# A change to a kernel

A Trainium2 kernel in raw Bass. Each change is traced through the code before it is run; then its result is given, and at the end why.

## The inputs

From the reference program:

~~~python
D_MODEL = 1024
BATCH = 1
SEQ = 256
DEPTH = 1
DEC_BATCH = 1
DEC_SEQ = 64
PAST_LEN = 128
CHUNK = 64
A_HEADS = 8
A_DK = 128
A_DV = 128
D_A = A_HEADS * A_DK
D_B = D_MODEL // 2
CONV_K = 31
N_EXPERTS = 16
N_GROUPS = 4
EXP_PER_GROUP = N_EXPERTS // N_GROUPS
TOP_K = 2
D_FF = D_MODEL
MASK_SCORE = -1.0e4
N_IN = 4 * D_A + 2 * D_B + 2 * D_MODEL
SPLITS = [D_A, 2 * D_A, 3 * D_A, 4 * D_A, 4 * D_A + D_B, 4 * D_A + 2 * D_B,
          4 * D_A + 2 * D_B + D_MODEL]
DN_ALPHA = (2 * DEPTH) ** 0.25
DN_BETA = (8 * DEPTH) ** -0.25
LN_EPS = 1e-5
kernel_name = "hgrn2_conformer_gated_moe_stream_step"
_drawn_inputs = setup_inputs
def setup_inputs(seed: int = 0) -> dict:
    key = jax.random.key(seed)
    ks = jax.random.split(key, 32)
    n = lambda i, s: jax.random.normal(ks[i], s, jnp.float32)
    return {
        "x_prompt": n(0, (BATCH, SEQ, D_MODEL)),
        "x_sample": n(1, (DEC_BATCH, DEC_SEQ, D_MODEL)),
        "state_hgrn": 0.3 * n(2, (DEPTH, DEC_BATCH, A_HEADS, A_DK, A_DV)),
        "state_conv": 0.5 * n(3, (DEPTH, DEC_BATCH, CONV_K - 1, D_B)),
        "ln_in_g": 1.0 + 0.05 * n(4, (D_MODEL,)),
        "ln_in_b": 0.05 * n(5, (D_MODEL,)),
        "w_in": n(6, (DEPTH, D_MODEL, N_IN)) * D_MODEL ** -0.5,
        "lb_logits": 0.5 * n(7, (DEPTH, D_A)),
        "hg_norm_g": 1.0 + 0.05 * n(8, (DEPTH, A_DV)),
        "w_o_a": n(9, (DEPTH, D_A, D_MODEL)) * (D_A ** -0.5 * DN_BETA),
        "conv_w": n(10, (DEPTH, CONV_K, D_B)) * CONV_K ** -0.5,
        "conv_b": 0.02 * n(11, (DEPTH, D_B)),
        "cn_g": 1.0 + 0.05 * n(12, (DEPTH, D_B)),
        "cn_b": 0.05 * n(13, (DEPTH, D_B)),
        "w_o_b": n(14, (DEPTH, D_B, D_MODEL)) * (D_B ** -0.5 * DN_BETA),
        "w_out": n(15, (DEPTH, D_MODEL, D_MODEL)) * (D_MODEL ** -0.5 * DN_BETA),
        "ln1_g": 1.0 + 0.05 * n(16, (DEPTH, D_MODEL)),
        "ln1_b": 0.05 * n(17, (DEPTH, D_MODEL)),
        "w_router": n(18, (D_MODEL, N_EXPERTS)) * D_MODEL ** -0.5,
        "router_bias": 0.01 * n(19, (N_EXPERTS,)),
        "w_gate_e": n(20, (DEPTH, N_EXPERTS, D_MODEL, D_FF)) * D_MODEL ** -0.5,
        "w_up_e": n(21, (DEPTH, N_EXPERTS, D_MODEL, D_FF)) * D_MODEL ** -0.5,
        "w_down_e": n(22, (DEPTH, N_EXPERTS, D_FF, D_MODEL)) * (D_FF ** -0.5 * DN_BETA),
        "ln2_g": 1.0 + 0.05 * n(23, (DEPTH, D_MODEL)),
        "ln2_b": 0.05 * n(24, (DEPTH, D_MODEL)),
    }
def setup_inputs(seed=0):
    import zlib
    import numpy as np
    out = dict(_drawn_inputs(seed))
    spreads = {}
    factors = {'state_hgrn': 6.875, 'hg_norm_g': 4.051, 'conv_b': 4.279, 'cn_g': 4.054, 'cn_b': 3.331}
    for name, (base, spread) in spreads.items():
        noise = np.random.default_rng([zlib.crc32(name.encode()), seed]).standard_normal(out[name].shape)
        drawn = base * np.exp(spread * noise) if base else spread * noise
        out[name] = __import__('jax').numpy.asarray(drawn.astype(out[name].dtype))
    for name, factor in factors.items():
        out[name] = (out[name] * factor).astype(out[name].dtype)
    return out
~~~

## The kernel

This version passes the check below. Parts that the changes do not touch are left out, as marked.

~~~python
from contextlib import ExitStack
import concourse.bass as bass
from concourse import mybir
F32 = mybir.dt.float32
F32R = mybir.dt.float32r
BF16 = mybir.dt.bfloat16
I32 = mybir.dt.int32
ALU = mybir.AluOpType
ACT = mybir.ActivationFunctionType
AX_X = mybir.AxisListType.X
P = 128
D = 1024
KT = D // P
SEQ, DEC = 256, 64
T = SEQ + DEC
HEADS = 8
DB = 512
CT = DB // P
TAPS = 31
HALO = TAPS - 1
UW = HALO + SEQ + HALO + DEC
CW = UW - HALO
NE = 16
GR = 4
CAP = 64
# ... lines 26 to 31 stand in the diff
MASK_SCORE = -1.0e4
TILES = [(0, 128), (128, 128), (256, 64)]
LV = [64, 32, 16, 8, 4, 2, 1]
XO = [0] + [256 + i * T for i in range(6)]
XW = 256 + 6 * T
COFF = {"ident": 0, "reset": 128, "tri": 128 + T, "i64": 256 + T, "i16": 320 + T, "i4": 336 + T}
CWID = 340 + T
Q0, F0, V0, G0, UA0, UB0, GA0, GB0 = 0, D, 2 * D, 3 * D, 4 * D, 4 * D + DB, 5 * D, 6 * D
# ... lines 40 to 44 left out
    for t0, _ in TILES:
# ... lines 46 to 57 left out
class Chain:
    def __init__(self, eng, sem, per=0):
        self.eng, self.sem, self.per, self.base, self.n = eng, sem, per, 0, 0
    def turn(self, i):
        self.base, self.n = (i * self.per if self.per else 0), 0
    def __call__(self, ins):
        self.n += 1
        ins.then_inc(self.sem, 1)
        self.eng.wait_ge(self.sem, self.base + self.n)
    def end(self):
        assert self.n == self.per, (self.n, self.per)
def signal(eng, ins, sem, value):
    ins.then_inc(sem, 1)
    eng.wait_ge(sem, value)
def build(nc, a, o):
    with ExitStack() as ctx:
        def sb(name, shape, dt=F32):
            return ctx.enter_context(nc.sbuf_tensor(name, shape, dt))
        def sem(name):
            return ctx.enter_context(nc.semaphore(name))
        with ExitStack() as early:
            x_at, w_at = 8 * D, 16 * D
# ... lines 80 to 85 stand in the diff
        ones = ones_t[:, :]
        xT = sb("xT", [P, KT, T])
        mid = sb("mid", [P, KT * T + CT * CW + 4 * P])
        oT = mid[:, 0:KT * T].rearrange("p (k n) -> p k n", k=KT)
# ... lines 90 to 96 left out
        stats = sb("stats", [P, 3, 2, 6])
        mv = sb("mv", [P, 3, 2])
# ... lines 99 to 103 left out
        ps = ctx.enter_context(nc.psum_tensor("ps", [P, 8, 512], F32))
# ... lines 105 to 111 left out
        ident = cst[:, 0:P]
# ... lines 113 to 129 left out
        X = [ring[:, 0, b].rearrange("p k n -> p (k n)")[:, 0:XW] for b in range(2)]
# ... lines 131 to 134 left out
        sgb = sgbf.rearrange("p (k n) -> p k n", k=KT)
        sgt = sgtf.rearrange("p (b n) -> p b n", b=2)
        t12 = t12f.rearrange("p (b n) -> p b n", b=2)
# ... lines 138 to 142 left out
        g2 = mid[:, 3 * D:4 * D]
        x1T = xT
        b2, yaccf, wrt, rb, L16, S16, Z16, M16, N16, O1, O2, GT16, PS6, G3, G4, rt, cur, cnt, cnti, eXT0, ehs, eh, ehT, eos, ePm, eGm, eGT = carve(
            0, D, 3 * D, KT * NE, NE, *[48] * 8, 72, 24, 24, 144, 18, 20, 4, KT * P, D, D, KT * P, D, 384, 384, 384)
        yacc = yaccf.rearrange("p (t n) -> p t n", t=3)
        eXT = [v.rearrange("p (k n) -> p k n", k=KT) for v in (eXT0, xT[:, :, :].rearrange("p k n -> p (k n)")[:, 0:KT * P])]
        ehT = ehT.rearrange("p (k n) -> p k n", k=KT)
        ePm, eGm, eGT = (v.rearrange("p (t n) -> p t n", t=3) for v in (ePm, eGm, eGT))
        wrt = wrt.rearrange("p (k n) -> p k n", k=KT)
        L16, S16, Z16, M16, N16, O1, O2, GT16 = (v.rearrange("p (t n) -> p t n", t=3) for v in (L16, S16, Z16, M16, N16, O1, O2, GT16))
        PS6 = PS6.rearrange("p (m s) -> p m s", s=6)
        G3 = G3.rearrange("p (t g) -> p t g", t=6)
        G4 = G4.rearrange("p (t g) -> p t g", t=6)
        rt = rt.rearrange("p (w t n) -> p w t n", w=3, t=3)
        cur = cur.rearrange("p (w t e) -> p w t e", w=3, t=3)
        flag = cnti[:, 0:1].bitcast(I32)
        const_in, mask_in, rows_in, hrows_in, gb0_in = (sem(n) for n in ("const_in", "mask_in", "rows_in", "hrows_in", "gb0_in"))
        x_in = [sem(f"x_in{t}") for t in range(3)]
        setup_done, dve_step, act_step = sem("setup_done"), sem("dve_step"), sem("act_step")
        var0, rstd0, x0_ready, x0T_done, x0T_sb = (sem(n) for n in ("var0", "rstd0", "x0_ready", "x0T_done", "x0T_sb"))
        rowsT_done, params_ready = sem("rowsT_done"), sem("params_ready")
        wu_in = [sem(f"wu_in{c}") for c in range(CT)]
        u_done, sgu_ready, u_ready, conv_done, conv_step = (sem(n) for n in ("u_done", "sgu_ready", "u_ready", "conv_done", "conv_step"))
        xh_ready, xl_ready, whi_ready, wlo_ready, uhi_ready, ulo_ready, thi_ready, tlo_ready = (
# ... lines 167 to 173 stand in the diff
                 "eb_ready kde_ready xr_ready xk_ready a_done am_ready as_ready qeb_ready kdec_ready kT_done kT_sb s_done sa_sb o_done "
                 "osq_ready rms_done rstd_ready rstd_exp o_out so_ready so_stored hc_dve hp_dve hc_act hp_act hc_pool hp_pool ho_dve v_sb round")
        h = {n: sem(n) for n in names.split()}
        tailT_done, tail_sb, tail_stored = sem("tailT_done"), sem("tail_sb"), sem("tail_stored")
        cmean_done, cdiff_ready, csq_ready, cvar_done, crs_ready, cz_ready, cn_ready = (
            sem(n) for n in ("cmean_done", "cdiff_ready", "csq_ready", "cvar_done", "crs_ready", "cz_ready", "cn_ready"))
        wt_in = [sem(f"wt_in{b}") for b in range(2)]
        t_done, sgt_ready, m_ready = sem("t_done"), sem("sgt_ready"), sem("m_ready")
        wo_in = sem("wo_in")
# ... lines 183 to 195 stand in the diff
            return tiles[bass.ds(c, 1)].rearrange("o p n -> (o p) n")
        def flat(v):
            return v.rearrange("p k n -> p (k n)")
        su = ring[:, 3].rearrange("p b k n -> p (b k n)").rearrange("p (c s k n) -> p c s k n", c=CT, s=2, k=KT)
# ... lines 200 to 202 left out
        rf = ring[:, :, :, :, :].rearrange("p g b k n -> p (g b k n)")
        SLOT, PC = 8 * D, D
        xhF, xh = parts(split_x, 0, KT * T)
        _, xl = parts(split_x, KT * T, KT * T)
        whF, wh = parts(split_w, 0, 3 * PC)
        _, wl = parts(split_w, 3 * PC, 3 * PC)
# ... lines 209 to 224 left out
        def _(sp):
# ... lines 226 to 229 left out
            sp.dma_start(gb0[:, 0, :], bcast(a["ln_in_g"], D)).then_inc(gb0_in, 16)
            sp.dma_start(gb0[:, 1, :], bcast(a["ln_in_b"], D)).then_inc(gb0_in, 16)
# ... lines 232 to 240 left out
            def load_u(c):
                sp.dma_start(flat(su[:, c, 0]), cols(UA0, c)).then_inc(wu_in[c], 16)
                sp.dma_start(flat(su[:, c, 1]), cols(UB0, c)).then_inc(wu_in[c], 16)
            def load_head(i, b):
                c = 2 * i + b
                for s, first in enumerate((F0, Q0, G0, V0)):
                    sp.dma_start(flat(sh[:, b, s]), cols(first, c)).then_inc(wh_in[b], 16)
            def load_state(i, b):
                sp.dma_start(hSst[:, b, :], a["state_hgrn"][0, 0, bass.ds(2 * i + b, 1)].rearrange("o p n -> (o p) n")).then_inc(st_in[b], 16)
            def load_gates(i, b):
                c = 2 * i + b
                sp.dma_start(flat(stl[:, b, 0:8]), cols(GA0, c)).then_inc(wg_in[b], 16)
                sp.dma_start(flat(stl[:, b, 8:16]), cols(GB0, c)).then_inc(wg_in[b], 16)
            def load_oa(i, b):
                c = 2 * i + b
                sp.dma_start(flat(stl[:, b, 16:24]), column(w_oa_c, c)).then_inc(wt_in[b], 16)
# ... lines 257 to 284 left out
            sp.dma_start(flat(so), w_out_k).then_inc(wo_in, 16)
            sp.wait_ge(cvar_done, 1)
            sp.dma_start(gb1[:, 0, :], bcast(a["ln1_g"][0], D)).then_inc(gb1_in, 16)
            sp.dma_start(gb1[:, 1, :], bcast(a["ln1_b"][0], D)).then_inc(gb1_in, 16)
            sp.wait_ge(cn_ready, 8)
# ... lines 290 to 324 stand in the diff
                return pe.matmul(out, lhsT, rhs, start=start, stop=stop)
            pe.wait_ge(const_in, 16)
            pe.wait_ge(rows_in, 80)
            pe.wait_ge(hrows_in, 32)
            pe.wait_ge(setup_done, 1)
            for c in range(CT):
                pe.transpose(ps[:, 7, c * 64:c * 64 + 64], rows_a[0:64, c * P:c * P + P], ident[0:64, 0:64])
            pe.transpose(ps[:, 7, 256:265], hrows_a[0:9, :], ident[0:9, 0:9]).then_inc(rowsT_done, 1)
            def to_features(src, ready, done, copied, banks):
                for t, (_, n) in enumerate(TILES):
                    pe.wait_ge(ready, t + 1)
                    for hf in range(2):
                        bank = banks[2 * t + hf]
                        if bank in banks[:2 * t + hf]:
                            pe.wait_ge(copied, banks.index(bank) + 1)
                        for k in range(4):
                            last = pe.transpose(ps[:, bank, k * P:k * P + n], src[0:n, t, (4 * hf + k) * P:(4 * hf + k + 1) * P], ident[0:n, 0:n])
                        last.then_inc(done, 1)
            to_features(x0, x0_ready, x0T_done, x0T_sb, X0_BANKS)
            def project(bank, hi, lo):
                for k in range(KT):
                    for j, (w, x) in enumerate(((hi, xhk), (lo, xhk), (hi, xlk))):
                        last = mm(ps[:, bank, 0:T], w[:, k * P:k * P + P], x[:, k, :], k == 0 and j == 0, k == KT - 1 and j == 2)
# ... lines 348 to 367 left out
            def cur_v(i, b, first):
# ... lines 369 to 371 left out
                for t, (t0, n) in enumerate(TILES):
                    for k in range(KT):
                        last = mm(ps[0:n, 3, t * P:t * P + P], xT[:, k, t0:t0 + n], sh[:, b, 3, k, :], k == 0, k == KT - 1)
                last.then_inc(h["v_done"], 1)
            def levels(i, b, t, first):
                t0, n = TILES[t]
# ... lines 378 to 382 left out
                for lv in range(8):
# ... lines 384 to 391 left out
                    last = mm(ps[0:n, 4 + lv // 4, (lv % 4) * P:(lv % 4) * P + n], lo, ro, True, True)
                last.then_inc(h["a_done"], 1)
            def prev_kT(i, b, first):
# ... lines 395 to 397 left out
                for t, (t0, n) in enumerate(TILES):
                    last = pe.transpose(ps[0:n, 7, t * P:t * P + P], hkde[:, t0:t0 + n], ident)
                last.then_inc(h["kT_done"], 1)
            def prev_states(i, b):
# ... lines 402 to 404 left out
                for t, (t0, n) in enumerate(TILES):
                    last = mm(ps[:, 7, t * P:t * P + P], hkT[0:n, t, :], hV[0:n, t, :], True, True)
                last.then_inc(h["s_done"], 1)
            def prev_out(i, b, first):
# ... lines 409 to 420 left out
                mm(ps[:, 6, 256:320], hV[0:64, 2, :], hAS[0:64, 2, 0:64], False, True).then_inc(h["o_done"], 1)
            def rms(i, b):
# ... lines 423 to 425 left out
                mm(ps[:, 2, 0:T], ones, hosq, True, True).then_inc(h["rms_done"], 1)
# ... lines 427 to 472 left out
            mm(ps[:, 4, 0:T], ones, hosq, True, True).then_inc(h["rms_done"], 1)
# ... lines 474 to 482 left out
            def tail(i, b, first):
# ... lines 484 to 489 left out
                for k in range(KT):
                    last = mm(ps[:, 3 * b + 2, 0:T], stl[:, b, 16 + k, :], oT[:, k, :], k == 0, k == KT - 1)
                last.then_inc(t_done, 1)
# ... lines 493 to 499 left out
            for c in range(CT):
                last = mm(ps[:, 6, 0:CW], ones, cT[:, c, :], c == 0, c == CT - 1)
            last.then_inc(cmean_done, 1)
            tail(3, 0, False)
            pe.wait_ge(csq_ready, 1)
            for c in range(CT):
                last = mm(ps[:, 7, 0:CW], ones, csq[:, c, :], c == 0, c == CT - 1)
            last.then_inc(cvar_done, 1)
            tail(3, 1, False)
            pe.wait_ge(crs_ready, 1)
            for s in range(2):
                for c in range(CT):
                    last = pe.transpose(ps[0:HALO, 6 + s, c * P:c * P + P], utail[:, c, s, :], ident)
            last.then_inc(tailT_done, 1)
# ... lines 514 to 516 left out
            for d in range(KT):
                if d == 2:
                    pe.wait_ge(m_ready, 8)
                if d >= 4:
                    pe.wait_ge(mb_ready, d - 3)
                for k in range(CT):
                    last = mm(ps[:, (1, 2, 4, 5)[d % 4], 0:T], sob[k][:, d * P:d * P + P], cn[:, k, :], k == 0, k == CT - 1)
                last.then_inc(yb_done, 1)
            pe.wait_ge(mb_ready, 8)
            pe.wait_ge(wo_in, 16)
            for b in range(2):
                for t, (t0, n) in enumerate(TILES):
                    for k in range(4 * b, 4 * b + 4):
                        for hf in range(2):
                            last = mm(ps[0:n, 2 * t + hf, :], mT[:, k, t0:t0 + n], so[:, k, hf * 512:hf * 512 + 512], k == 0, k == KT - 1)
# ... lines 532 to 534 left out
                    if b == 1:
                        last.then_inc(mix_done, 1)
# ... lines 537 to 539 left out
            for t, (t0, n) in enumerate(TILES):
                for k in range(KT):
                    last = mm(ps[0:n, 4, t * NE:t * NE + NE], x1T[:, k, t0:t0 + n], wrt[:, k, :], k == 0, k == KT - 1)
            last.then_inc(logit_done, 1)
            pe.wait_ge(chosen, 1)
            for t in range(3):
                for s in range(t + 1):
                    last = mm(ps[:, 5, t * NE:t * NE + NE], tri if s == t else ones, rt[:, 1, s, :], s == 0, s == t)
            for s in range(3):
# ... lines 549 to 563 stand in the diff
                    pe.wait_ge(e["y_added"], y_used)
                for k in range(KT):
                    for t in range(3):
                        last = mm(ps[:, 4 + k // 4, (k % 4) * P:(k % 4) * P + P], x1[:, t, k * P:k * P + P], ePm[:, t, :], t == 0, t == 2)
                last.then_inc(e["eXT_done"], 1)
# ... lines 569 to 579 stand in the diff
                pe.wait_ge(e["eh_ready"], n + 1)
                for k in range(KT):
                    last = pe.transpose(ps[:, k // 4, (k % 4) * P:(k % 4) * P + P], eh[:, k * P:k * P + P], ident)
                last.then_inc(e["ehT_done"], 1)
                pe.wait_ge(e["gpick_ready"], n + 1)
                for t, (_, c) in enumerate(TILES):
                    last = pe.transpose(ps[:, 2, t * P:t * P + c], eGm[0:c, t, :], ident[0:c, 0:c])
                last.then_inc(e["eGT_done"], 1)
# ... lines 588 to 594 stand in the diff
                pe.wait_ge(e["eos_ready"], n + 1)
                pe.wait_ge(e["eGT_sb"], n + 1)
                for t, (_, c) in enumerate(TILES):
                    for hf in range(2):
                        j = 2 * t + hf
# ... lines 600 to 605 stand in the diff
                if not begin:
                    scatter(n - 1)
                up(i, b)
# ... lines 609 to 614 stand in the diff
            expert_pair(0, 1)
            with pe.Fori(1, PAIRS // 2 - 1) as i:
                expert_pair(i, 0)
# ... lines 618 to 624 stand in the diff
                gate(n, i, b)
                up(i, b)
                hidden_T(n)
                down(n, i, b)
                scatter(n)
            more = pe.value_load(flag[0:1, :], min_val=0, max_val=1)
            with pe.If(more != 0):
                with pe.Fori(1, ROUNDS) as r:
# ... lines 633 to 638 stand in the diff
            act.preload_act_table_set("natural_log_exp_and_others")
            act.wait_ge(setup_done, 1)
            def rstd_of(var, ready, ch):
                for t in range(3):
                    act.wait_ge(var, t + 1)
                    ch(act.activation(rstd3[:, t:t + 1], mv[:, t, 1:2], ACT.Ln, bias=eps1[:, :]))
                    signal(act, act.activation(rstd3[:, t:t + 1], rstd3[:, t:t + 1], ACT.Exp, scale=-0.5), ready, t + 1)
            rstd_of(var0, rstd0, step)
            def copy_features(dst, done, copied, banks, high=None):
                for t, (t0, n) in enumerate(TILES):
                    for hf in range(2):
                        act.wait_ge(done, 2 * t + hf + 1)
                        src = ps[:, banks[2 * t + hf], :].rearrange("p (k n) -> p k n", k=4)[:, :, 0:n]
# ... lines 652 to 673 left out
            def t_high(i, b, first=False):
                n = 2 * i + b
                act.wait_ge(wg_in[b], i * 32 + 32)
                if not first:
                    act.wait_ge(t_done, n - 1)
                    act.dma_start(flat(stl[:, b, 16:24]), column(w_oa_c, n)).then_inc(wt_in[b], 16)
# ... lines 680 to 756 left out
            def store_states(i, b):
                n = 2 * i + b
                act.wait_ge(h["so_ready"], n + 1)
                for s, name in enumerate(("new_hgrn_prompt", "new_hgrn_sample")):
                    act.dma_start(o[name][0, 0, bass.ds(n, 1)].rearrange("o p n -> (o p) n"), hSo[:, s, :]).then_inc(h["so_stored"], 16)
# ... lines 762 to 822 left out
            def tail(i, b, first=False):
# ... lines 824 to 828 left out
                dst = sgb[:, bass.ds(n, 1), :].rearrange("p o n -> p (o n)")
# ... lines 830 to 840 left out
            act.wait_ge(h["so_stored"], 256)
# ... lines 842 to 852 left out
            for s in range(2):
                signal(act, act.activation(ncv[0:HALO, s, :], ps[0:HALO, 6 + s, :], ACT.Copy), tail_sb, s + 1)
                act.dma_start(o[("new_conv_prompt", "new_conv_sample")[s]][0, 0], ncv[0:HALO, s, :]).then_inc(tail_stored, 16)
            act.preload_act_table_set("natural_log_exp_and_others")
            rstd_of(var1, rstd1, step)
            copy_features(x1T, x1T_done, x1T_sb, X1_BANKS)
            act.wait_ge(lmax_ready, 1)
            signal(act, act.activation(L16, L16, ACT.Exp), lexp_ready, 1)
            act.wait_ge(x1_ready, 3)
            for t, (_, n) in enumerate(TILES):
                signal(act, act.activation(yacc[0:n, t, :], x1[0:n, t, :], ACT.Copy, scale=ALPHA), yacc_ready, t + 1)
            def gather_copy(n, b):
# ... lines 865 to 871 stand in the diff
                signal(act, act.activation(ehT[:, 0:4, :], ps[:, 0, :].rearrange("p (k n) -> p k n", k=4), ACT.Copy), e["ehT_a"], n + 1)
# ... lines 873 to 879 stand in the diff
                gate_silu(n)
                if not end:
                    gather_copy(n + 1, 1 - b)
# ... lines 883 to 891 left out
            with act.Fori(0, PAIRS // 2 - 1) as i:
                expert_pair(i, 0)
                expert_pair(i, 1)
            expert_pair(PAIRS // 2 - 1, 0)
            expert_pair(PAIRS // 2 - 1, 1, end=True)
            more = act.value_load(flag[0:1, :], min_val=0, max_val=1)
            with act.If(more != 0):
                with act.Fori(1, ROUNDS) as r:
# ... lines 900 to 913 stand in the diff
            pc = Chain(pool, h["hp_pool"], 6)
            def key_decay(i, b):
                n = 2 * i + b
                cc.turn(n)
                pool.wait_ge(h["b_ready"], n + 1)
                for lv, hs in enumerate(LV):
# ... lines 920 to 990 left out
        def _(dve):
            step = Chain(dve, dve_step)
# ... lines 993 to 997 left out
            def norm_stats(halves, t, n, ch):
                for hf in range(2):
                    ch(dve.bn_stats(stats[0:n, t, hf, :], halves[hf]))
            def norm_apply(dst, src, t, n, g, b, rstd, ready, ch):
                ch(dve.scalar_tensor_tensor(dst, src, mv[0:n, t, 0:1], g, ALU.subtract, ALU.mult))
                dve.wait_ge(rstd, t + 1)
                signal(dve, dve.scalar_tensor_tensor(dst, dst, rstd3[0:n, t:t + 1], b, ALU.mult, ALU.add), ready, t + 1)
# ... lines 1005 to 1102 left out
            def prev_final(i, b, first):
# ... lines 1104 to 1106 left out
                if not first:
                    dve.wait_ge(h["so_stored"], 32 * n)
# ... lines 1109 to 1155 left out
            vc = Chain(dve, conv_step)
# ... lines 1157 to 1190 left out
            for c in range(CT):
                ins = dve.tensor_tensor(cT[:, c, :], cT[:, c, :], crs, ALU.subtract)
                if c < CT - 1:
                    step(ins)
# ... lines 1195 to 1197 left out
            for c in range(CT):
                ins = dve.tensor_tensor(cT[:, c, :], cT[:, c, :], crs, ALU.mult)
                if c < CT - 1:
                    step(ins)
# ... lines 1202 to 1211 stand in the diff
                norm_stats([ps[0:n, 2 * t, :], ps[0:n, 2 * t + 1, :]], t, n, step)
                signal(dve, dve.bn_aggr(mv[0:n, t, :], stats[0:n, t, :, :].rearrange("p s n -> p (s n)")), var1, t + 1)
            def apply1(t, n):
                norm_apply(x1[0:n, t, :], ps[0:n, 2 * t:2 * t + 2, :].rearrange("p b n -> p (b n)"), t, n, gb1[0:n, 0, :], gb1[0:n, 1, :], rstd1, x1_ready, step)
            step(dve.memset(x1[DEC:P, 2, :], 0.0))
            dve.wait_ge(gb1_in, 32)
            stats1(0, 128)
            apply1(0, 128)
            stats1(1, 128)
# ... lines 1221 to 1283 stand in the diff
            def picks(n, p):
                pk.turn(n)
                pk(dve.tensor_copy(cur, rt[:, :, :, bass.ds(2 * p, 2)]))
                for t in range(3):
                    for m in range(2):
                        ins = dve.tensor_scalar(ePm[:, t, 64 * m:64 * m + 64], i64, cur[:, 0, t, m:m + 1], cur[:, 1, t, m:m + 1], ALU.is_equal, ALU.mult)
# ... lines 1290 to 1293 left out
            def gate_picks(n, used=None):
# ... lines 1295 to 1297 left out
                for t in range(3):
                    for m in range(2):
                        ins = dve.tensor_scalar(eGm[:, t, 64 * m:64 * m + 64], i64, cur[:, 0, t, m:m + 1], cur[:, 2, t, m:m + 1], ALU.is_equal, ALU.mult)
                        if (t, m) != (2, 1):
                            gk(ins)
                signal(dve, ins, e["gpick_ready"], n + 1)
                gk.end()
            def gather_copy(n, b):
# ... lines 1306 to 1312 stand in the diff
                dve.wait_ge(e["ehT_done"], n + 1)
                signal(dve, dve.tensor_copy(ehT[:, 4:8, :], ps[:, 1, :].rearrange("p (k n) -> p k n", k=4)), e["ehT_b"], n + 1)
            def add_outputs(n):
                for t, (_, c) in enumerate(TILES):
                    for hf in range(2):
                        j = 2 * t + hf
                        dve.wait_ge(e["y_done"], 6 * n + j + 1)
                        yv = yacc[0:c, t, hf * 512:hf * 512 + 512]
                        signal(dve, dve.tensor_tensor(yv, yv, ps[0:c, 4 + j % 2, :], ALU.add), e["y_added"], 6 * n + j + 1)
# ... lines 1322 to 1332 left out
            def late_pair(i, r, b):
# ... lines 1334 to 1339 left out
                add_outputs(n)
            dve.wait_ge(yacc_ready, 3)
            dve.wait_ge(tail_stored, 32)
            picks(0, 0)
            gather_copy(0, 0)
            expert_pair(0, 0, begin=True)
            expert_pair(0, 1)
            with dve.Fori(1, PAIRS // 2 - 1) as i:
                expert_pair(i, 0)
# ... lines 1349 to 1376 stand in the diff
_OUTS = [("y_prompt", (1, SEQ, D)), ("y_sample", (1, DEC, D)), ("new_hgrn_prompt", (1, 1, HEADS, P, P)), ("new_conv_prompt", (1, 1, HALO, DB)),
         ("new_hgrn_sample", (1, 1, HEADS, P, P)), ("new_conv_sample", (1, 1, HALO, DB))]
def kernel(**inputs):
    import numpy as _np
# ... lines 1381 to 1384 left out
    given = {n: _np.ascontiguousarray(inputs[n]) for n in _INS}
    given["consts"], given["masks"] = shape_constants()
    for n in ("w_in", "w_o_a"):
        w = given[n][0]
# ... lines 1389 to 1395 stand in the diff
    for name, shape in _OUTS:
        o[name] = nc.dram_tensor(f"out_{name}", shape, F32, kind="ExternalOutput").ap()
    build(nc, a, o)
    r = _run(nc, [arrays], core_ids=[0])
    return tuple(r.results[0][f"out_{name}"] for name, _ in _OUTS)
~~~

## The check

Each version is built for the chip and then run in the instruction-level simulator with its race detector on. The run must end, and the outputs must be finite and agree with the reference within bounds. A version can fail by a data race, a semaphore race, a deadlock, NaN or inf, wrong values, a read of memory that it has not written, or a refusal by the build. The simulator fills memory that was never written with NaN and refuses most reads of bytes that still belong to an earlier tile.

## Change 1, to the kernel above

~~~diff
--- before.py
+++ after.py
@@ -26,6 +26,8 @@
 PAIRS = NE // 2
 ROUNDS = T // CAP
 RING = 4
+SLOTS = 8
+PARTS = 12
 EPS = 1e-5
 ALPHA = 2.0 ** 0.25
 QSCALE = float(P) ** -0.5
@@ -80,6 +82,7 @@
             split_t, split_x, _, split_w = (early.enter_context(nc.sbuf_tensor(name, [P, n], F32R)) for name, n in (
                 ("split_t", x_at), ("split_x", 2 * KT * T), ("split_gap", w_at - x_at - 2 * KT * T), ("split_w", 6 * D)))
         ring = sb("ring", [P, RING, 2, 4, D])
+        wring = ring[:, :, :, :, :].rearrange("p g b k n -> p (g b k n)").rearrange("p (g m k n) -> p g m k n", g=SLOTS, m=2, k=2)
         slots = ring[:, RING - 1].rearrange("p b k n -> p b (k n)")
         cst = sb("cst", [P, CWID])
         ones_t = sb("ones", [P, P])
@@ -167,7 +170,7 @@
             sem(n) for n in ("xh_ready", "xl_ready", "whi_ready", "wlo_ready", "uhi_ready", "ulo_ready", "thi_ready", "tlo_ready"))
         wg_in = [sem(f"wg_in{b}") for b in range(2)]
         wb_in = sem("wb_in")
-        yb_done, mb_ready, mb_step = sem("yb_done"), sem("mb_ready"), sem("mb_step")
+        yb_done, mb_ready = sem("yb_done"), sem("mb_ready")
         wh_in = [sem(f"wh_in{b}") for b in range(2)]
         st_in = [sem(f"st_in{b}") for b in range(2)]
         names = ("f_done q_done g_done v_done e_ready ls_ready w_ready k_ready b_ready dr_ready dl_ready kexp_ready E_ready q_sb gc_ready gx_ready sg_ready "
@@ -183,13 +186,13 @@
         gb1_in, gb2_in, wrt_in, rb_in = (sem(n) for n in ("gb1_in", "gb2_in", "wrt_in", "rb_in"))
         mix_done, var1, rstd1, x1_ready, x1T_done, x1T_sb = (sem(n) for n in ("mix_done", "var1", "rstd1", "x1_ready", "x1T_done", "x1T_sb"))
         yacc_ready = sem("yacc_ready")
-        logit_done, route_step, lmax_ready, lexp_ready, chosen, pos_done, routed = (
-            sem(n) for n in ("logit_done", "route_step", "lmax_ready", "lexp_ready", "chosen", "pos_done", "routed"))
-        group_in = [sem(f"group_in{g}") for g in range(RING)]
+        logit_done, lmax_ready, lexp_ready, chosen, pos_done, routed = (
+            sem(n) for n in ("logit_done", "lmax_ready", "lexp_ready", "chosen", "pos_done", "routed"))
+        group_in = [sem(f"group_in{g}") for g in range(SLOTS)]
         names = ("group_used pick_ready gpick_ready eXT_done eXT_a eXT_b eGT_done eGT_sb silu_ready eh_ready ehT_done ehT_a ehT_b "
-                 "eos_ready y_done y_added pick_step gpick_step")
+                 "eos_ready y_done y_added pick_step gpick_step y_back")
         e = {n: sem(n) for n in names.split()}
-        var2, rstd2, y_ready, y_stored, norm_step = (sem(n) for n in ("var2", "rstd2", "y_ready", "y_stored", "norm_step"))
+        var2, rstd2, y_ready, y_stored = (sem(n) for n in ("var2", "rstd2", "y_ready", "y_stored"))
         w_in_c, w_oa_c, w_out_k = a["w_in"], a["w_o_a"], a["w_out"]
         w_ob_k = a["w_o_b"][0].rearrange("(k p) n -> p k n", p=P)
         def column(tiles, c):
@@ -290,35 +293,46 @@
             sp.dma_start(g2, bcast(a["ln2_g"][0], D)).then_inc(gb2_in, 16)
             experts = [a[n] for n in ("w_gate_e", "w_up_e", "w_down_e")]
             def load_group(i, g):
-                src = experts[g % 6 // 2]
+                src = experts[g % PARTS // 4]
                 for m in range(2):
-                    sp.dma_start(flat(ring[:, g % RING, m]), column(src, 2 * (4 * i + 2 * (g // 6) + m) + g % 2)).then_inc(group_in[g % RING], 16)
+                    sp.dma_start(flat(wring[:, g % SLOTS, m]), column(src, 4 * (4 * i + 2 * (g // PARTS) + m) + g % 4)).then_inc(group_in[g % SLOTS], 16)
             sp.wait_ge(t_done, 8)
             load_group(0, 0)
+            load_group(0, 1)
             sp.wait_ge(yb_done, 8)
-            load_group(0, 1)
+            load_group(0, 2)
             load_group(0, 3)
+            load_group(0, 6)
+            load_group(0, 7)
             sp.wait_ge(mb_ready, 8)
             sp.dma_start(wrt, a["w_router"].rearrange("(k p) n -> p k n", p=P)).then_inc(wrt_in, 16)
             sp.dma_start(rb, bcast(a["router_bias"], NE)).then_inc(rb_in, 16)
             sp.wait_ge(mix_done, 3)
-            load_group(0, 2)
+            load_group(0, 4)
+            load_group(0, 5)
             sp.dma_start(b2, bcast(a["ln2_b"][0], D)).then_inc(gb2_in, 16)
-            for g in range(RING, 12):
-                sp.wait_ge(e["group_used"], g - RING + 1)
+            for g in range(SLOTS, 2 * PARTS):
+                sp.wait_ge(e["group_used"], g - SLOTS + 1)
                 load_group(0, g)
             with sp.Fori(1, PAIRS // 2) as i:
-                for g in range(12):
-                    sp.wait_ge(e["group_used"], 12 * i + g - RING + 1)
+                for g in range(2 * PARTS):
+                    sp.wait_ge(e["group_used"], 2 * PARTS * i + g - SLOTS + 1)
                     load_group(i, g)
             sp.wait_ge(routed, 1)
             more = sp.value_load(flag[0:1, :], min_val=0, max_val=1)
             with sp.If(more != 0):
                 with sp.Fori(1, ROUNDS) as r:
                     with sp.Fori(0, PAIRS // 2) as i:
-                        for g in range(12):
-                            sp.wait_ge(e["group_used"], 6 * PAIRS * r + 12 * i + g - RING + 1)
+                        for g in range(2 * PARTS):
+                            sp.wait_ge(e["group_used"], PARTS * PAIRS * r + 2 * PARTS * i + g - SLOTS + 1)
                             load_group(i, g)
+            sp.wait_ge(tail_stored, 32)
+            sp.wait_ge(h["so_stored"], 256)
+            for t, (t0, c) in enumerate(TILES):
+                sp.wait_ge(y_ready, t + 1)
+                dst = o["y_prompt"][0, t0:t0 + c] if t < 2 else o["y_sample"][0]
+                sp.dma_start(dst, yacc[0:c, t, :]).then_inc(y_stored, 16)
+            sp.wait_ge(y_stored, 48)
         @block.tensor
         def _(pe):
             def mm(out, lhsT, rhs, start, stop):
@@ -549,15 +563,15 @@
                 last = mm(ps[:, 5, 3 * NE:4 * NE], ones, rt[:, 1, s, :], s == 0, s == 2)
             last.then_inc(pos_done, 1)
             def both(bank, lhs, g):
-                for kk in range(4):
-                    k = 4 * (g % 2) + kk
+                for kk in range(2):
+                    k = 2 * (g % 4) + kk
                     for hf in range(2):
                         for m in range(2):
-                            last = mm(ps[64 * m:64 * m + 64, bank + hf, :], lhs[:, k, 64 * m:64 * m + 64], ring[:, g % RING, m, kk, hf * 512:hf * 512 + 512],
+                            last = mm(ps[64 * m:64 * m + 64, bank + hf, :], lhs[:, k, 64 * m:64 * m + 64], wring[:, g % SLOTS, m, kk, hf * 512:hf * 512 + 512],
                                       k == 0, k == KT - 1)
                 return last
             def group(g, i):
-                pe.wait_ge(group_in[g % RING], 32 * (12 // RING) * i + 32 * (g // RING) + 32)
+                pe.wait_ge(group_in[g % SLOTS], 32 * (2 * PARTS // SLOTS) * i + 32 * (g // SLOTS) + 32)
             def gather(n, b, y_used):
                 pe.wait_ge(e["pick_ready"], n + 1)
                 if y_used is not None:
@@ -569,11 +583,11 @@
             def gate(n, i, b):
                 pe.wait_ge(e["eXT_a"], n + 1)
                 pe.wait_ge(e["eXT_b"], n + 1)
-                for g in range(6 * b, 6 * b + 2):
+                for g in range(PARTS * b, PARTS * b + 4):
                     group(g, i)
                     both(0, eXT[b], g).then_inc(e["group_used"], 1)
             def up(i, b):
-                for g in range(6 * b + 2, 6 * b + 4):
+                for g in range(PARTS * b + 4, PARTS * b + 8):
                     group(g, i)
                     both(2, eXT[b], g).then_inc(e["group_used"], 1)
             def hidden_T(n):
@@ -588,7 +602,7 @@
             def down(n, i, b):
                 pe.wait_ge(e["ehT_a"], n + 1)
                 pe.wait_ge(e["ehT_b"], n + 1)
-                for g in range(6 * b + 4, 6 * b + 6):
+                for g in range(PARTS * b + 8, PARTS * b + 12):
                     group(g, i)
                     both(6, ehT, g).then_inc(e["group_used"], 1)
             def scatter(n):
@@ -600,6 +614,16 @@
                         if j >= 2:
                             pe.wait_ge(e["y_added"], 6 * n + j - 1)
                         mm(ps[0:c, 4 + j % 2, :], eGT[:, t, 0:c], eos[:, hf * 512:hf * 512 + 512], True, True).then_inc(e["y_done"], 1)
+            def sums_back():
+                for t, (_, c) in enumerate(TILES):
+                    for hf in range(2):
+                        last = mm(ps[0:c, 2 * t + hf, :], ident[0:c, 0:c], yacc[0:c, t, hf * 512:hf * 512 + 512], True, False)
+                return last
+            def last_scatter(n):
+                pe.wait_ge(e["eos_ready"], n + 1)
+                for t, (_, c) in enumerate(TILES):
+                    for hf in range(2):
+                        mm(ps[0:c, 2 * t + hf, :], eGT[:, t, 0:c], eos[:, hf * 512:hf * 512 + 512], False, True).then_inc(e["y_done"], 1)
             def expert_pair(i, b, begin=False, end=False):
                 n = 2 * i + b
                 gate(n, i, b)
@@ -609,6 +633,12 @@
                 if not end:
                     gather(n + 1, 1 - b, None if begin else 6 * n)
                 hidden_T(n)
+                if end:
+                    pe.wait_ge(e["ehT_a"], n + 1)
+                    pe.wait_ge(e["ehT_b"], n + 1)
+                    pe.wait_ge(e["eGT_sb"], n + 1)
+                    pe.wait_ge(e["y_added"], 6 * n)
+                    sums_back()
                 down(n, i, b)
             gather(0, 0, None)
             expert_pair(0, 0, begin=True)
@@ -618,7 +648,7 @@
                 expert_pair(i, 1)
             expert_pair(PAIRS // 2 - 1, 0)
             expert_pair(PAIRS // 2 - 1, 1, end=True)
-            scatter(PAIRS - 1)
+            last_scatter(PAIRS - 1)
             def late_pair(i, b):
                 n = 2 * i + b
                 gather(n, b, 6 * n)
@@ -633,6 +663,12 @@
                     with pe.Fori(0, PAIRS // 2) as i:
                         late_pair(PAIRS // 2 * r + i, 0)
                         late_pair(PAIRS // 2 * r + i, 1)
+                pe.wait_ge(e["y_added"], 6 * PAIRS * ROUNDS)
+                pe.wait_ge(e["eos_ready"], PAIRS * ROUNDS)
+                for t, (_, c) in enumerate(TILES):
+                    for hf in range(2):
+                        last = mm(ps[0:c, 2 * t + hf, :], ident[0:c, 0:c], yacc[0:c, t, hf * 512:hf * 512 + 512], True, True)
+                last.then_inc(e["y_back"], 1)
         @block.scalar
         def _(act):
             step = Chain(act, act_step)
@@ -865,7 +901,7 @@
                 act.wait_ge(e["eXT_done"], n + 1)
                 signal(act, act.activation(eXT[b][:, 0:4, :], ps[:, 4, :].rearrange("p (k n) -> p k n", k=4), ACT.Copy), e["eXT_a"], n + 1)
             def gate_silu(n):
-                act.wait_ge(e["group_used"], 6 * n + 2)
+                act.wait_ge(e["group_used"], PARTS * n + 4)
                 signal(act, act.activation(ehs, ps[:, 0:2, :].rearrange("p b n -> p (b n)"), ACT.Silu), e["silu_ready"], n + 1)
             def hidden_copy(n):
                 act.wait_ge(e["ehT_done"], n + 1)
@@ -873,7 +909,7 @@
                 act.wait_ge(e["eGT_done"], n + 1)
                 signal(act, act.activation(eGT[:, :, :].rearrange("p t n -> p (t n)")[:, 0:T], ps[:, 2, 0:T], ACT.Copy), e["eGT_sb"], n + 1)
             def down_copy(n):
-                act.wait_ge(e["group_used"], 6 * n + 6)
+                act.wait_ge(e["group_used"], PARTS * n + 12)
                 signal(act, act.activation(eos, ps[:, 6:8, :].rearrange("p b n -> p (b n)"), ACT.Copy), e["eos_ready"], n + 1)
             def expert_pair(i, b, end=False):
                 n = 2 * i + b
@@ -900,14 +936,9 @@
                     with act.Fori(0, PAIRS // 2) as i:
                         late_pair(PAIRS // 2 * r + i, 0)
                         late_pair(PAIRS // 2 * r + i, 1)
+                act.wait_ge(var2, 6)
+            act.preload_act_table_set("natural_log_exp_and_others")
             rstd_of(var2, rstd2, step)
-            act.wait_ge(tail_stored, 32)
-            act.wait_ge(h["so_stored"], 256)
-            for t, (t0, c) in enumerate(TILES):
-                act.wait_ge(y_ready, t + 1)
-                dst = o["y_prompt"][0, t0:t0 + c] if t < 2 else o["y_sample"][0]
-                act.dma_start(dst, yacc[0:c, t, :]).then_inc(y_stored, 16)
-            act.wait_ge(y_stored, 48)
         @block.gpsimd
         def _(pool):
             cc = Chain(pool, h["hc_pool"], 12)
@@ -1202,10 +1233,9 @@
             signal(dve, ins, cz_ready, 1)
             tail(3, 1)
             step(dve.tensor_scalar(alI, ident, ALPHA, None, ALU.mult))
-            bc = Chain(dve, mb_step)
             for d in range(KT):
                 dve.wait_ge(yb_done, d + 1)
-                bc(dve.tensor_tensor(t12[:, d % 2, :], ps[:, (1, 2, 4, 5)[d % 4], 0:T], sgb[:, d, :], ALU.mult))
+                step(dve.tensor_tensor(t12[:, d % 2, :], ps[:, (1, 2, 4, 5)[d % 4], 0:T], sgb[:, d, :], ALU.mult))
                 signal(dve, dve.tensor_tensor(mT[:, d, :], mT[:, d, :], t12[:, d % 2, :], ALU.add), mb_ready, d + 1)
             def stats1(t, n):
                 dve.wait_ge(mix_done, t + 1)
@@ -1221,63 +1251,62 @@
             apply1(1, 128)
             stats1(2, 64)
             apply1(2, 64)
-            rs = Chain(dve, route_step)
-            rs(dve.memset(L16, 0.0))
+            step(dve.memset(L16, 0.0))
             dve.wait_ge(logit_done, 1)
             for t, (_, n) in enumerate(TILES):
-                rs(dve.tensor_copy(L16[0:n, t, :], ps[0:n, 4, t * NE:t * NE + NE]))
+                step(dve.tensor_copy(L16[0:n, t, :], ps[0:n, 4, t * NE:t * NE + NE]))
             mx = cnt[:, 0:3]
             w3 = [P, 3, NE]
             def b3(v):
                 return v.rearrange("p (t o) -> p t o", o=1).to_broadcast(w3)
             def bi(v):
                 return v.rearrange("p (o n) -> p o n", o=1).to_broadcast(w3)
-            rs(dve.tensor_reduce(mx, L16, AX_X, ALU.max))
+            step(dve.tensor_reduce(mx, L16, AX_X, ALU.max))
             signal(dve, dve.tensor_tensor(L16, L16, b3(mx), ALU.subtract), lmax_ready, 1)
             dve.wait_ge(lexp_ready, 1)
-            rs(dve.tensor_reduce(mx, L16, AX_X, ALU.add))
-            rs(dve.reciprocal(mx, mx))
-            rs(dve.tensor_tensor(S16, L16, b3(mx), ALU.mult))
+            step(dve.tensor_reduce(mx, L16, AX_X, ALU.add))
+            step(dve.reciprocal(mx, mx))
+            step(dve.tensor_tensor(S16, L16, b3(mx), ALU.mult))
             dve.wait_ge(rb_in, 16)
-            rs(dve.tensor_tensor(Z16, S16, bi(rb), ALU.add))
+            step(dve.tensor_tensor(Z16, S16, bi(rb), ALU.add))
             zg = Z16.rearrange("p t (g s) -> p (t g) s", g=GR)
-            rs(dve.tensor_tensor(PS6[:, :, 0:3], zg[:, :, 0:3], zg[:, :, 1:4], ALU.add))
-            rs(dve.tensor_tensor(PS6[:, :, 3:5], zg[:, :, 0:2], zg[:, :, 2:4], ALU.add))
-            rs(dve.tensor_tensor(PS6[:, :, 5:6], zg[:, :, 0:1], zg[:, :, 3:4], ALU.add))
+            step(dve.tensor_tensor(PS6[:, :, 0:3], zg[:, :, 0:3], zg[:, :, 1:4], ALU.add))
+            step(dve.tensor_tensor(PS6[:, :, 3:5], zg[:, :, 0:2], zg[:, :, 2:4], ALU.add))
+            step(dve.tensor_tensor(PS6[:, :, 5:6], zg[:, :, 0:1], zg[:, :, 3:4], ALU.add))
             gsc, gone = G3[:, 0:3, :], G3[:, 3:6, :]
-            rs(dve.tensor_reduce(gsc.rearrange("p t g -> p (t g)"), PS6, AX_X, ALU.max))
+            step(dve.tensor_reduce(gsc.rearrange("p t g -> p (t g)"), PS6, AX_X, ALU.max))
             def first_best(score, one, idx, n, work):
                 wide = [P, 3, n]
                 bb = lambda v: v.rearrange("p (t o) -> p t o", o=1).to_broadcast(wide)
                 ib = idx.rearrange("p (o n) -> p o n", o=1).to_broadcast(wide)
-                rs(dve.tensor_reduce(mx, score, AX_X, ALU.max))
-                rs(dve.tensor_tensor(one, score, bb(mx), ALU.is_equal))
-                rs(dve.tensor_scalar(work, one, -1.0e3, 1.0e3, ALU.mult, ALU.add))
-                rs(dve.tensor_tensor(work, work, ib, ALU.add))
-                rs(dve.tensor_reduce(mx, work, AX_X, ALU.min))
-                rs(dve.tensor_tensor(one, work, bb(mx), ALU.is_equal))
+                step(dve.tensor_reduce(mx, score, AX_X, ALU.max))
+                step(dve.tensor_tensor(one, score, bb(mx), ALU.is_equal))
+                step(dve.tensor_scalar(work, one, -1.0e3, 1.0e3, ALU.mult, ALU.add))
+                step(dve.tensor_tensor(work, work, ib, ALU.add))
+                step(dve.tensor_reduce(mx, work, AX_X, ALU.min))
+                step(dve.tensor_tensor(one, work, bb(mx), ALU.is_equal))
             first_best(gsc, gone, i4, GR, G4[:, 0:3, :])
             def by_group(v):
                 return v.rearrange("p t (g o) -> p (t g) o", o=1).to_broadcast([P, 3 * GR, NE // GR])
             mg = M16.rearrange("p t (g s) -> p (t g) s", g=GR)
-            rs(dve.tensor_tensor(mg, zg, by_group(gone), ALU.mult))
-            rs(dve.tensor_scalar(G4[:, 0:3, :], gone, -MASK_SCORE, MASK_SCORE, ALU.mult, ALU.add))
-            rs(dve.tensor_tensor(mg, mg, by_group(G4[:, 0:3, :]), ALU.add))
+            step(dve.tensor_tensor(mg, zg, by_group(gone), ALU.mult))
+            step(dve.tensor_scalar(G4[:, 0:3, :], gone, -MASK_SCORE, MASK_SCORE, ALU.mult, ALU.add))
+            step(dve.tensor_tensor(mg, mg, by_group(G4[:, 0:3, :]), ALU.add))
             first_best(M16, O1, i16, NE, N16)
-            rs(dve.scalar_tensor_tensor(M16, O1, -1.0e9, M16, ALU.mult, ALU.add))
+            step(dve.scalar_tensor_tensor(M16, O1, -1.0e9, M16, ALU.mult, ALU.add))
             first_best(M16, O2, i16, NE, N16)
-            rs(dve.tensor_tensor(O1, O1, O2, ALU.add))
-            rs(dve.tensor_tensor(GT16, O1, S16, ALU.mult))
-            rs(dve.tensor_reduce(mx, GT16, AX_X, ALU.add))
-            rs(dve.reciprocal(mx, mx))
-            rs(dve.tensor_tensor(rt[:, 2], GT16, b3(mx), ALU.mult))
-            rs(dve.memset(O1[64:128, 2, :], 0.0))
-            rs(dve.memset(rt[64:128, 2, 2, :], 0.0))
+            step(dve.tensor_tensor(O1, O1, O2, ALU.add))
+            step(dve.tensor_tensor(GT16, O1, S16, ALU.mult))
+            step(dve.tensor_reduce(mx, GT16, AX_X, ALU.add))
+            step(dve.reciprocal(mx, mx))
+            step(dve.tensor_tensor(rt[:, 2], GT16, b3(mx), ALU.mult))
+            step(dve.memset(O1[64:128, 2, :], 0.0))
+            step(dve.memset(rt[64:128, 2, 2, :], 0.0))
             signal(dve, dve.tensor_copy(rt[:, 1], O1), chosen, 1)
             dve.wait_ge(pos_done, 1)
-            rs(dve.tensor_copy(rt[:, 0], ps[:, 5, 0:3 * NE].rearrange("p (t n) -> p t n", t=3)))
-            rs(dve.tensor_reduce(cnt[:, 4:5], ps[:, 5, 3 * NE:4 * NE], AX_X, ALU.max))
-            rs(dve.tensor_scalar(cnt[:, 5:6], cnt[:, 4:5], float(CAP), None, ALU.is_gt))
+            step(dve.tensor_copy(rt[:, 0], ps[:, 5, 0:3 * NE].rearrange("p (t n) -> p t n", t=3)))
+            step(dve.tensor_reduce(cnt[:, 4:5], ps[:, 5, 3 * NE:4 * NE], AX_X, ALU.max))
+            step(dve.tensor_scalar(cnt[:, 5:6], cnt[:, 4:5], float(CAP), None, ALU.is_gt))
             signal(dve, dve.tensor_copy(flag, cnt[:, 5:6]), routed, 1)
             pk = Chain(dve, e["pick_step"], 6)
             gk = Chain(dve, e["gpick_step"], 5)
@@ -1306,7 +1335,7 @@
                 dve.wait_ge(e["eXT_done"], n + 1)
                 signal(dve, dve.tensor_copy(eXT[b][:, 4:8, :], ps[:, 5, :].rearrange("p (k n) -> p k n", k=4)), e["eXT_b"], n + 1)
             def hidden(n):
-                dve.wait_ge(e["group_used"], 6 * n + 4)
+                dve.wait_ge(e["group_used"], PARTS * n + 8)
                 dve.wait_ge(e["silu_ready"], n + 1)
                 signal(dve, dve.tensor_tensor(eh, ehs, ps[:, 2:4, :].rearrange("p b n -> p (b n)"), ALU.mult), e["eh_ready"], n + 1)
             def hidden_copy(n):
@@ -1349,28 +1378,29 @@
                 expert_pair(i, 1)
             expert_pair(PAIRS // 2 - 1, 0)
             expert_pair(PAIRS // 2 - 1, 1, end=True)
-            add_outputs(PAIRS - 1)
+            dve.wait_ge(gb2_in, 32)
+            def stats2(t, n, ch, round_done):
+                norm_stats([ps[0:n, 2 * t, :], ps[0:n, 2 * t + 1, :]], t, n, ch)
+                signal(dve, dve.bn_aggr(mv[0:n, t, :], stats[0:n, t, :, :].rearrange("p s n -> p (s n)")), var2, 3 * round_done + t + 1)
+            for t, (_, c) in enumerate(TILES):
+                dve.wait_ge(e["y_done"], 6 * (PAIRS - 1) + 2 * t + 2)
+                stats2(t, c, step, 0)
             more = dve.value_load(flag[0:1, :], min_val=0, max_val=1)
             with dve.If(more != 0):
+                for t, (_, c) in enumerate(TILES):
+                    for hf in range(2):
+                        signal(dve, dve.tensor_copy(yacc[0:c, t, hf * 512:hf * 512 + 512], ps[0:c, 2 * t + hf, :]), e["y_added"], 6 * (PAIRS - 1) + 2 * t + hf + 1)
                 with dve.Fori(1, ROUNDS) as r:
                     dve.tensor_scalar(rt[:, 0], rt[:, 0], float(-CAP), None, ALU.add).then_inc(h["round"], 1)
                     with dve.Fori(0, PAIRS // 2) as i:
                         dve.wait_ge(h["round"], r)
                         late_pair(i, r, 0)
                         late_pair(i, r, 1)
-            ns = Chain(dve, norm_step)
-            def stats2(t, n):
-                norm_stats([yacc[0:n, t, 0:512], yacc[0:n, t, 512:1024]], t, n, ns)
-                signal(dve, dve.bn_aggr(mv[0:n, t, :], stats[0:n, t, :, :].rearrange("p s n -> p (s n)")), var2, t + 1)
-            def apply2(t, n):
-                norm_apply(yacc[0:n, t, :], yacc[0:n, t, :], t, n, g2[0:n, :], b2[0:n, :], rstd2, y_ready, ns)
-            dve.wait_ge(gb2_in, 32)
-            stats2(0, 128)
-            apply2(0, 128)
-            stats2(1, 128)
-            apply2(1, 128)
-            stats2(2, 64)
-            apply2(2, 64)
+                dve.wait_ge(e["y_back"], 1)
+                for t, (_, c) in enumerate(TILES):
+                    stats2(t, c, vc, 1)
+            for t, (_, c) in enumerate(TILES):
+                norm_apply(yacc[0:c, t, :], ps[0:c, 2 * t:2 * t + 2, :].rearrange("p b n -> p (b n)"), t, c, g2[0:c, :], b2[0:c, :], rstd2, y_ready, step)
 _INS = ["x_prompt", "x_sample", "state_hgrn", "state_conv", "ln_in_g", "ln_in_b", "w_in", "lb_logits", "hg_norm_g", "w_o_a",
         "conv_w", "conv_b", "cn_g", "cn_b", "w_o_b", "w_out", "ln1_g", "ln1_b", "w_router", "router_bias", "w_gate_e",
         "w_up_e", "w_down_e", "ln2_g", "ln2_b"]
@@ -1389,7 +1419,7 @@
         given[n] = _np.ascontiguousarray(w.reshape(KT, P, -1, P).transpose(2, 1, 0, 3)).reshape(-1, P, KT * P)
     given["w_out"] = _np.ascontiguousarray(given["w_out"][0].reshape(KT, P, D).transpose(1, 0, 2)).reshape(P, KT * D)
     for n in ("w_gate_e", "w_up_e", "w_down_e"):
-        given[n] = _np.ascontiguousarray(given[n][0].reshape(2 * NE, 4, P, D).transpose(0, 2, 1, 3)).reshape(2 * NE, P, 4 * D)
+        given[n] = _np.ascontiguousarray(given[n][0].reshape(4 * NE, 2, P, D).transpose(0, 2, 1, 3)).reshape(4 * NE, P, 2 * D)
     for name, v in given.items():
         arrays[f"in_{name}"] = v
         a[name] = nc.dram_tensor(f"in_{name}", v.shape, mybir.dt.from_np(v.dtype), kind="ExternalInput").ap()
~~~

### Trace

1. The hunks in order.
- `SLOTS = 8`, `PARTS = 12`; `wring` views `ring` as 8 slots of [2, 2, 1024].
- Semaphores: `mb_step`, `route_step`, `norm_step` go; `group_in` grows to 8; `y_back` is new.
- SP: `load_group` fills half-size slots, waits rescaled; the y stores move here from ACT.
- PE: `both`, `group`, `gate`, `up`, `down` rescaled; new `sums_back` and `last_scatter` on banks 0 to 5; a copy-back inside the `If`.
- ACT: `group_used` thresholds rescaled; `wait_ge(var2, 6)` in the `If`; a table preload; stores removed.
- DVE: chains `bc`, `rs`, `ns` become `step`; `stats2` and `norm_apply` read PSUM; the `If` copies PSUM to `yacc`.
- Host: expert weights reshaped to [64, 128, 2048].

2. Layout. `ring` holds 4·2·4·1024 = 32768 elements a partition; a slot is 4096. Old slot s is new slots 2s and 2s+1, so the early loads (0,1 after `t_done`; 2,3,6,7 after `yb_done`; 4,5 after `mix_done`) cover the same bytes under the same waits as old 0; 1,3; 2. Host row 4e+q holds k-tiles 2q, 2q+1. The load index `4*(expert)+g%4` matches `k = 2*(g%4)+kk`. For i=3, g=23, m=1: 4·(12+2+1)+3 = 63, inside 64. `g % PARTS // 4` gives gate for 0-3, up for 4-7, down for 8-11. Layout agrees.

3. Ring counts. Each group adds 32 to its slot; one i has 24 groups, 3 per slot, 96. PE waits 96i + 32(g//8) + 32: g=0 gives 32, g=8 gives 64, i=3, g=23 gives 384 = 12 loads. SP loads global group G after `group_used` ≥ G−7, that is after group G−8, the slot's previous user, has finished, so one fill per slot is in flight. ACT and DVE thresholds 12n+4, 12n+8, 12n+12 mark the ends of gate, up and down. For n=7 they are 88, 92, 96. Late rounds use 96r + 24i + g − 7, and PE's index 4r+i continues the same count.

4. Chains. `step` has `per=0` and a Python counter. The replaced calls stand outside any `Fori` or `If`, so counts stay exact. Inside the `If` the code uses `vc`, whose later increments are not needed after the branch; the `step` calls of `norm_apply` follow the six-plus pre-branch ones. ACT's `rstd_of(var2, ...)` uses its own `step` outside the branch as before.

5. Are banks 0 to 5 free when `sums_back` writes them (n=7)? Bank 0: silu and `ehT_a` read; `ehT_a` ≥ 8 closes it. Bank 1: `ehT_b` ≥ 8. Bank 2: `eGT_sb` ≥ 8. Bank 3: DVE `hidden`, closed by `eh_ready` in `hidden_T`. Banks 4, 5: gather copies closed by `eXT_a`, `eXT_b` in `gate`, the adds of pair 6 by `y_added` ≥ 42. That same wait makes `yacc` complete for pairs 0 to 6 (6 adds each). Can these be met before `down(7)`? ACT's `hidden_copy(7)` needs only `ehT_done` and `eGT_done`, both issued in `hidden_T`. The order of DVE's `expert_pair` is left out; `scatter(6)` precedes `up`, and the adds need only `y_done` ≥ 42.

6. Accumulation. `sums_back` starts one group per bank with `start=True`, over all 512 columns and c partitions. `down(7)` runs between on banks 6, 7. The Trainium skill, "PSUM — Partial Sum Buffer", states that a first matmul clears bits only in its own bank, so banks 0 to 5 keep theirs and `last_scatter` with `start=False` adds. `eGT` was waited for in the `end` block, `eos` by `eos_ready` ≥ 8. The result is `yacc` plus pair 7's output, what `add_outputs(7)` formed. `y_done` runs 43 to 48; DVE waits 42+2t+2 = 44, 46, 48 and reads banks 2t, 2t+1 only, while PE writes higher banks.

7. Path without overflow. `stats2` raises `var2` to 1, 2, 3. ACT waits `var2` ≥ t+1, writes `rstd3`, raises `rstd2`. `norm_apply` reads PSUM as its single PSUM tensor input, writes `yacc[:, t]`. PE's read of `yacc` in `sums_back` precedes `last_scatter` on PE, and the Trainium skill, "TensorE: Matmul & The Clock Gate", states that matmuls complete in program order; DVE waited `y_done` ≥ 48. SP stores after `y_ready` ≥ t+1 and waits `y_stored` ≥ 48. The two waits removed from ACT reappear on SP. This path holds.

8. Is the overflow path taken? The flag is max count > 64. 320 tokens with two choices give 640 assignments over 16 experts, mean 40, spread near 6 if uniform. Exceeding 64 needs marked imbalance; `x1` carries a common part (`ln1_b` 0.05, mixer means), `router_bias` 0.01 against scores near 1/16. Unlikely for uniform routing, possible with these biases. The path has to be traced.

9. Overflow path, first late pair, n=8. DVE copies banks 0 to 5 into `yacc`, raising `y_added` 43 to 48. PE's `gather(8, 0, 48)` waits `pick_ready` ≥ 9 and `y_added` ≥ 48 before writing banks 4, 5; `gate` on banks 0, 1 follows. DVE's stats reads precede those copies with waits after each, so they are covered as well. `y_done` stands at 48, so `scatter(8)` and `add_outputs(8)` continue at 49. The final count is 6·8·5 = 240, matching `6 * PAIRS * ROUNDS`.

10. Copy-back in the `If`. It writes banks 0 to 5 after `y_added` ≥ 240. ACT's last reads of banks 0, 2, 4 were waited for in `down(39)`, `scatter(39)` and `gate(39)`; `eos_ready` ≥ 40 holds. DVE waits `y_back` ≥ 1, attached to the last matmul. `stats2(..., 1)` rewrites `stats` and `mv`, raising `var2` to 4, 5, 6. Does ACT read `mv` early? Inside its `If` it waits `var2` ≥ 6 before `rstd_of`, so it sees the second statistics; its waits for 1, 2, 3 then pass trivially. `vc`'s base depends on lines 1157 to 1190, left out; its `per` is 0, so the count continues.

11. `flag` reads. DVE's `value_load` follows its own signalled write; the PE and ACT loads are unchanged in place.

12. Build. Build. Semaphores change by +4 +1 −3 = +2; the total is not formed here. New matmul operands `ident` and `yacc` are both fp32 SBUF, output 512 columns, one bank. `bn_stats` on a 512-wide PSUM bank is a legal DVE read of fp32. `yacc[64:128, 2]` is never read. SBUF does not grow.

13. Weighing. No printed line yields a fault on either path. The riskiest new access is `sums_back` overwriting banks 4, 5 and reading `yacc` while DVE adds pair 6; `pe.wait_ge(e["y_added"], 6 * n)` closes it. The residual risks are an objection to open accumulation groups or the semaphore count, and the unseen `vc` chain. The forecast is a pass.

Verdict before the run: it passes the check (chance of passing: 77 in 100).

### Result

The version passed the check. It also gave the right result on a Trainium2 chip.

## Why change 1 passed

A near version deadlocked:

~~~text
DeadlockException: Deadlock detected!
simulate(): machine quiescent with 5 timeline(s) still parked — deadlock:
  Core 0: DVE waits for an instruction of its own.
  The program has branches, so an instruction said to be still to come may never run.
  Core 0: DVE is stuck at I-7228 (EventSemaphore, just before kernel.py:1035): dve_step (Sem109) is 95 and must be >= 101. DVE I-7231 (TensorScalarPtr, kernel.py:1033) would add 1, but comes 2 instructions after this wait, on the same engine; 1 more instruction would add to it.
[cut]
~~~

From that version to this one:

~~~diff
--- before.py
+++ after.py
@@ -1399,5 +1399,5 @@
                 dve.wait_ge(e["y_back"], 1)
                 for t, (_, c) in enumerate(TILES):
-                    stats2(t, c, step, 1)
+                    stats2(t, c, vc, 1)
             for t, (_, c) in enumerate(TILES):
                 norm_apply(yacc[0:c, t, :], ps[0:c, 2 * t:2 * t + 2, :].rearrange("p b n -> p (b n)"), t, c, g2[0:c, :], b2[0:c, :], rstd2, y_ready, step)
~~~

`Chain.__call__` counts in Python: each call adds 1 to `self.n` and emits `wait_ge(self.sem, self.base + self.n)`. The count is fixed when the code is traced, so it also advances for calls inside a branch that never runs. The change moves the DVE chains `bc`, `rs` and `ns` onto `step` and adds a second statistics pass inside `dve.If(more != 0)`, followed by `norm_apply(..., step)` after the branch. A `step` call inside the branch would shift every later wait on `dve_step`.

The line `stats2(t, c, vc, 1)` keeps it right: the branch counts on `conv_step`, and no printed line uses `vc` after the branch.

The near version had `stats2(t, c, step, 1)`. `norm_stats` calls the chain twice a tile, so three tiles add 6 to the count. With the branch skipped, the semaphore stayed at 94, the first `ch(...)` of `norm_apply` raised it to 95 (the message lists two increments still to come, those of tiles 1 and 2), and its wait asked for 94 + 6 + 1 = 101. The message gives "dve_step (Sem109) is 95 and must be >= 101", and the increments still to come stand behind the wait on DVE itself. The rule comes from the code. The gap of 6 indicates a skipped branch, so the overflow path is likely not run.

The trace in hindsight. Step 4 decided it: the `step` calls "stand outside any `Fori` or `If`", and the branch uses `vc`, whose increments are not needed afterwards. Step 8's doubt is likely settled: the near version's gap of 6 (101 − 95) shows the branch skipped, so steps 9 and 10 cover code not run. Step 12's doubt over the semaphore count and step 13's over open accumulation groups are settled by the passed check and the right result on the chip. Step 5 rested on DVE's left-out `expert_pair`, step 10 on the left-out uses of `vc`; that base remains untested. Step 8's spread was a guess.

To carry over. When a change merges semaphore chains whose wait values come from a Python counter, or adds chained instructions inside a runtime `If`, check that no chain used inside the branch is used again after it, by counting its increments on the path that skips the branch.
